# A change to a kernel

A Trainium2 kernel in raw Bass. Each change is traced through the code before it is run; then its result is given, and at the end why.

## The inputs

From the reference program:

~~~python
D_MODEL = 1024
BATCH = 1
SEQ = 512
DEPTH = 2
CHUNK = 64
Q_BLOCK = 128
DSA_Q_BLOCK = 64
ROPE_THETA = 10000.0
HEAD_DIM = 64
LN_EPS = 1e-5
DIFF_HEADS = 4
DIFF_V_DIM = 2 * HEAD_DIM
DSA_HEADS = 8
IDX_HEADS = 4
DSA_TOPK_MAX = 256
IDX_W_SCALE = (IDX_HEADS * HEAD_DIM) ** -0.5
FOX_HEADS = 8
N_BRANCH = 3
BRANCH_WIDTH = 512
N_EXPERTS = 32
N_GROUPS = 4
EXPERTS_PER_GROUP = N_EXPERTS // N_GROUPS
TOP_K = 2
D_EXPERT = 512
MOE_BLOCK = 128
DEEPNORM_ALPHA = (2 * DEPTH) ** 0.25
DEEPNORM_BETA = (8 * DEPTH) ** -0.25
DIFF_QK_WIDTH = DIFF_HEADS * 2 * HEAD_DIM
DIFF_V_WIDTH = DIFF_HEADS * DIFF_V_DIM
DSA_WIDTH = DSA_HEADS * HEAD_DIM
IDX_Q_WIDTH = IDX_HEADS * HEAD_DIM
FOX_WIDTH = FOX_HEADS * HEAD_DIM
IN_SPLITS = (DIFF_QK_WIDTH, DIFF_QK_WIDTH, DIFF_V_WIDTH,
             DSA_WIDTH, DSA_WIDTH, DSA_WIDTH,
             IDX_Q_WIDTH, HEAD_DIM, IDX_HEADS,
             FOX_WIDTH, FOX_WIDTH, FOX_WIDTH, FOX_HEADS,
             N_BRANCH * D_MODEL)
def setup_inputs(seed: int = 0) -> dict:
    key = jax.random.key(seed)
    ks = jax.random.split(key, 20)
    def nrm(k, shape, scale):
        return jax.random.normal(k, shape, jnp.float32) * scale
    x = nrm(ks[0], (BATCH, SEQ, D_MODEL), 1.0)
    offset = jax.random.randint(ks[1], (BATCH, 1), 0, SEQ, dtype=jnp.int32)
    positions = offset + jnp.arange(SEQ, dtype=jnp.int32)[None, :]
    return {
        'x': x,
        'positions': positions,
        'ln_in_g': 1.0 + nrm(ks[2], (D_MODEL,), 0.02),
        'ln_in_b': nrm(ks[3], (D_MODEL,), 0.02),
        'w_in': nrm(ks[4], (DEPTH, D_MODEL, IN_WIDTH), D_MODEL ** -0.5),
        'b_forget': 3.0 + nrm(ks[5], (DEPTH, FOX_HEADS), 0.5),
        'diff_lam': nrm(ks[6], (DEPTH, 4, HEAD_DIM), 0.1),
        'diff_norm_g': 1.0 + nrm(ks[7], (DEPTH, DIFF_V_DIM), 0.02),
        'w_br': nrm(ks[8], (DEPTH, N_BRANCH, BRANCH_WIDTH, D_MODEL),
                    BRANCH_WIDTH ** -0.5 * DEEPNORM_BETA),
        'w_o': nrm(ks[9], (DEPTH, D_MODEL, D_MODEL), D_MODEL ** -0.5 * DEEPNORM_BETA),
        'ln1_g': 1.0 + nrm(ks[10], (DEPTH, D_MODEL), 0.02),
        'ln1_b': nrm(ks[11], (DEPTH, D_MODEL), 0.02),
        'w_router': nrm(ks[12], (D_MODEL, N_EXPERTS), D_MODEL ** -0.5),
        'b_router': nrm(ks[13], (N_EXPERTS,), 0.01),
        'w_gate': nrm(ks[14], (DEPTH, N_EXPERTS, D_MODEL, D_EXPERT), D_MODEL ** -0.5),
        'w_up': nrm(ks[15], (DEPTH, N_EXPERTS, D_MODEL, D_EXPERT), D_MODEL ** -0.5),
        'w_down': nrm(ks[16], (DEPTH, N_EXPERTS, D_EXPERT, D_MODEL),
                      D_EXPERT ** -0.5 * DEEPNORM_BETA),
        'ln2_g': 1.0 + nrm(ks[17], (DEPTH, D_MODEL), 0.02),
        'ln2_b': nrm(ks[18], (DEPTH, D_MODEL), 0.02),
    }
def setup_inputs(seed=0):
    import zlib
    import numpy as np
    out = dict(_drawn_inputs(seed))
    spreads = {}
    factors = {'diff_norm_g': 3.552}
    for name, (base, spread) in spreads.items():
        noise = np.random.default_rng([zlib.crc32(name.encode()), seed]).standard_normal(out[name].shape)
        drawn = base * np.exp(spread * noise) if base else spread * noise
        out[name] = __import__('jax').numpy.asarray(drawn.astype(out[name].dtype))
    for name, factor in factors.items():
        out[name] = (out[name] * factor).astype(out[name].dtype)
    return out
~~~

## The kernel

This version passes the check below. Parts that the changes do not touch are left out, as marked.

~~~python
import math
from contextlib import ExitStack
import numpy as np
import concourse.bass as bass
from concourse import mybir
ALU = mybir.AluOpType
ACT = mybir.ActivationFunctionType
AX = mybir.AxisListType
F32 = mybir.dt.float32
BF16 = mybir.dt.bfloat16
I32 = mybir.dt.int32
F32R = mybir.dt.float32r
U32 = mybir.dt.uint32
P = 128
T = 512
NT = T // P
D = 1024
KD = D // P
DEPTH = 2
# ... lines 20 to 40 left out
PAIRS = 4
NSTEP = PAIRS * NT
Q_ORDER = (0, 3, 1, 2)
CAP = 64
NOV = (2 * T - 1) // CAP
OVQ = (T - 1) // CAP
NBLK = NEXP + NOV
# ... lines 48 to 53 stand in the diff
UNIT = PIECE // 4
# ... lines 55 to 59 left out
    def __init__(self, book, name, sem, turns=NTURN):
        self.book, self.sem, self.turns = book, sem, turns
# ... lines 62 to 64 left out
        book.live[name] = self.n
    def tick(self, key=None, by=1):
        s = self.book.scope
        self.n[s] += by
        if key is not None:
            self.marks[key] = (s, self.n[s])
        return by
# ... lines 72 to 85 left out
    def at(self, key, l=0, i=NTURN - 1):
        s, n = self.marks.get(key, ("pre", 0))
        return self.value(s, n, l, i)
# ... lines 89 to 94 left out
        self.totals, self.marks, self.live, self.where, self.scope = {}, {}, {}, {}, "pre"
# ... lines 96 to 99 left out
class Bank:
    def __init__(self, book, b, tensor, full, read):
        self.t = tensor
        self.full = Signal(book, f"bank{b}", full)
        self.read = read
def trunk(nc, book, ins, out):
# ... lines 106 to 109 left out
    h_rows = nc.dram_tensor("h_rows", [T, D], F32).ap()
    y_halves = nc.dram_tensor("y_halves", [2 * T * 2, D // 2], F32).ap()
    with ExitStack() as ctx:
        def sb(name, shape, dt=F32):
            return ctx.enter_context(nc.sbuf_tensor(name, shape, dt))
        def signal(name, turns=NTURN):
            return Signal(book, name, ctx.enter_context(nc.semaphore(name)), turns)
        ps = ctx.enter_context(nc.psum_tensor("ps", [P, 8, 512], F32))
        bank = [Bank(book, b, ps[:, b, :], ctx.enter_context(nc.semaphore(f"bank{b}_full")),
                     ctx.enter_context(nc.semaphore(f"bank{b}_read"))) for b in range(8)]
        h = sb("h", [P, NT, D])
        with nc.sbuf_tensor("xslot", [P, XRING - RING, PIECE], F32) as xslot:
            pass
        hT_hi, hT_lo = sb("hT_hi", [P, KD, T], F32R), sb("hT_lo", [P, KD, T], F32R)
        w_hi, w_lo = sb("w_hi", [P, 2, UNIT], F32R), sb("w_lo", [P, 2, UNIT], F32R)
        ring = sb("ring", [P, RING, PIECE])
# ... lines 126 to 140 left out
        br = sb("br", [P, NEXP])
# ... lines 142 to 150 left out
        scr = sb("scr", [P, 18176])
        qT = scr[:, 0:2048].rearrange("p (b t) -> p b t", t=T)
        kT = scr[:, 2048:4096].rearrange("p (b t) -> p b t", t=T)
        v = scr[:, 4096:6144].rearrange("p (b t) -> p b t", t=T)
        yT = scr[:, 6144:10240].rearrange("p (b t) -> p b t", t=T)
        iqT = scr[:, 6144:7168].rearrange("p (b t) -> p b t", t=T)
        ikT = scr[:, 7168:7680]
        oT = scr[:, 10240:12288].rearrange("p (b t) -> p b t", t=T)
        pbuf = scr[:, 12288:14336].rearrange("p (n j k) -> p n j k", n=2, j=2)
# ... lines 160 to 166 stand in the diff
        relu = [scr[:, 14336:14848], scr[:, 14848:15360]]
        ffx, ffe = scr[0:8, 15360:15872], scr[0:8, 15872:16384]
        lamv = scr[:, 7680:7936].rearrange("p (a d) -> p a d", d=HD)
        score3 = sb("score3", [P, T])
# ... lines 171 to 199 left out
        both = scr[:, RT + 816:RT + 880].bitcast(BF16).rearrange("p (t e) -> p t e", e=NEXP)
# ... lines 201 to 230 left out
        idle = ctx.enter_context(nc.semaphore("idle"))
# ... lines 232 to 260 left out
        p_ready = signal("p_ready")
# ... lines 262 to 267 stand in the diff
        rows_written = signal("rows_written")
# ... lines 269 to 289 left out
        pieces = ["idx"]
# ... lines 291 to 297 stand in the diff
            return slots[slot].rearrange("p (k c) -> p k c", k=k0)
        IDX_W, IWT, FFT = 424, 32, 64
        idx_cols = ring[:, in_slot["idx"], 0:KD * IDX_W].rearrange("p (k c) -> p k c", c=IDX_W)
        units = [(name, q) for name in pieces if name[1:] != "br" and name[:2] != "wo" for q in range(4)]
        unit_no = {unit: n for n, unit in enumerate(units)}
        def raw_unit(name, q):
            w = cols(in_slot[name])
# ... lines 305 to 320 left out
        def wait_unit_used(eng, name, q, l):
# ... lines 322 to 324 left out
            else:
                b = book.where.get(key, 0)
                eng.wait_ge(bank[b].full.sem, bank[b].full.at(key, l))
        last_reader = {"wo0": ("m", NT - 1, 1), "wo1": ("m", NT - 1, 1)}
# ... lines 329 to 335 stand in the diff
            return Q_ORDER[n % NT]
        def tok(t):
            return slice(t * P, (t + 1) * P)
        with nc.Block() as block:
            def over_load(sp, one, j, b):
                sp.wait_ge(over_y.sem, over_y.value("over", 0, 0, b))
                alone(sp)
                e = sp.value_load(sched[0:1, bass.ds(j + 1, 1)], min_val=0, max_val=NEXP - 1)
                for s, w in enumerate((w_gate, w_up, w_down)):
                    src = w[one, bass.ds(e, 1)].rearrange("o q p c -> p (o q c)")
                    sp.dma_start(ring[:, s, :], src).then_inc(over_w.sem, over_w.tick(by=16))
                sp.wait_ge(over_y.sem, over_y.value("over", 1, 0, b))
                alone(sp)
            def alone(eng):
                eng.sem_inc(idle, 1)
# ... lines 351 to 354 left out
            def overflow(eng, l, body):
# ... lines 356 to 358 left out
                before = eng.snap(blocks_before[eng.engine], min_val=0, max_val=NOV * DEPTH)
# ... lines 360 to 367 left out
            def _(sp):
                book.scope = "pre"
                sp.dma_start(r1.bitcast(I32), positions[0].partition_broadcast(P)).then_inc(
                    pos_land.sem, pos_land.tick("all", 16))
                sp.dma_start(cf[:, :], c_f32).then_inc(pos_land.sem, pos_land.tick("all", 16))
                sp.dma_start(h[:, :, :], x[0].rearrange("(t p) d -> p t d", p=P)).then_inc(
                    x_land.sem, x_land.tick("all", 16))
                for src, dst in ((c_bf16, cb[:, :]),
# ... lines 376 to 379 left out
                    sp.dma_start(dst, src).then_inc(const_land.sem, const_land.tick("all", 16))
                count_blocks(sp)
                with sp.Fori(0, DEPTH) as l:
                    book.scope = "layer"
                    one = bass.ds(l, 1)
                    def multiplied(key, i=NTURN - 1):
                        b = book.where.get(key, 0)
                        sp.wait_ge(bank[b].full.sem, bank[b].full.at(key, l, i))
                        alone(sp)
                    def released(name):
                        if name in last_reader:
                            multiplied(last_reader[name])
                        else:
                            sp.wait_ge(lo_ready.sem, lo_ready.at((name, 3), l))
# ... lines 394 to 400 stand in the diff
                                    (b_forget[one, :].rearrange("o c -> c o"), b_f[FFT:FFT + 8, :]),
                                    (diff_lam[one].rearrange("o a d -> (o a d)").partition_broadcast(P),
                                     lamv[:, :, :].rearrange("p a d -> p (a d)")),
# ... lines 404 to 411 stand in the diff
                                     (w_in[one, :, COL["ik"]:COL["iw"] + 32].rearrange("o (k p) c -> p (o k) c", p=P),
# ... lines 413 to 415 left out
                        elif name[1:] == "br":
                            parts = [(w_br[one, WBR[name[0]]].rearrange("o (k p) c -> p (o k) c", p=P), cols(s, KB))]
                        elif name[:2] == "wo":
# ... lines 419 to 423 left out
                        for src, dst in parts:
                            sp.dma_start(dst, src).then_inc(land[s].sem, land[s].tick(name, 16))
                    def expert_piece(n, key, e):
                        s, m = expert_slot(n // 3, n % 3), n % 3
                        src = (w_gate, w_up, w_down)[m][one, e].rearrange("o q p c -> p (o q c)")
                        sp.dma_start(slots[s], src).then_inc(land[s].sem, land[s].tick(key, 16))
# ... lines 430 to 437 stand in the diff
                    with sp.Fori(0, NTURN - 1) as i:
                        book.scope = "pair"
                        for n in range(3 * EPT):
                            used(n, i)
                            after = n + XRING
                            expert_piece(after % (3 * EPT), None, bass.ds(i * EPT + after // 3, 1))
                    book.scope = "tail"
                    for n in range(3 * EPT - XRING):
                        used(n)
                        after = n + XRING
# ... lines 448 to 451 left out
                    sp.wait_ge(got_used.sem, got_used.at(0, l))
                    alone(sp)
            @block.tensor
            def _(pe):
                mm = nc.tensor.matmul
                turn = {"pj": 0}
                def free(b, l=0, i=0):
                    pe.wait_ge(bank[b].read, bank[b].full.now(l, i))
                def filled(ins, b, key):
                    book.where[key] = b
                    ins.then_inc(bank[b].full.sem, bank[b].full.tick(key))
                def in_sbuf(b, key, l=0, i=NTURN - 1):
                    pe.wait_ge(bank[b].read, bank[b].full.at(key, l, i))
# ... lines 465 to 477 left out
                def split_product(out, a, b, first, last):
                    mm(out, a[0], b[1], start=first, stop=False)
                    mm(out, a[1], b[0], start=False, stop=False)
                    return mm(out, a[0], b[0], start=False, stop=last)
                def unit(name, q, l):
                    pe.wait_ge(lo_ready.sem, lo_ready.at((name, q), l))
                    parts = [unit_part(part, name, q) for part in (w_hi, w_lo)]
                    return lambda k, c=slice(None): [part[:, k, c] for part in parts]
                def hT(k, c=slice(None)):
                    return hT_hi[:, k, c], hT_lo[:, k, c]
                def project(key, l, name, q, b=None):
                    if b is None:
                        b = turn["pj"] % 4
                        turn["pj"] += 1
                    w = unit(name, q, l)
                    free(b, l)
                    for k in range(KD):
                        ins = split_product(bank[b].t, w(k), hT(k), k == 0, k == KD - 1)
                    filled(ins, b, key)
# ... lines 497 to 529 left out
                def queries_keys_values(br, l):
# ... lines 531 to 534 left out
                    first = turn["pj"]
                    turn["pj"] += NT
                    for q in range(4):
                        w = unit(name, q, l)
                        for t in range(NT):
                            b = (first + t) % 4
                            if q == 0:
                                free(b, l)
                            for k in range(2):
                                ins = split_product(bank[b].t, hT(2 * q + k, tok(t)), w(k), q + k == 0, q + k == 4)
                            if q == 3:
                                filled(ins, b, (name, t))
                        if q < 3:
                            ins.then_inc(unit_used.sem, unit_used.tick((name, q)))
# ... lines 549 to 557 stand in the diff
                        pe.wait_ge(keep_ready.sem, keep_ready.at("keep", l))
                    for t in range(NT):
                        in_sbuf(book.where[(br + "v", t)], (br + "v", t), l)
                    def scores(n):
                        p, t = n // NT, tile_of(n)
                        W = width(t)
                        part = br != "s" or t == 0
                        for j in range(2):
                            free(2 * (n % 2) + j, l)
# ... lines 567 to 570 left out
                        for j in range(2):
                            b = 2 * (n % 2) + j
                            o = bank[b].t
                            if br == "f":
                                mm(o[:, 0:W], pick[:, 2 * p + j:2 * p + j + 1].to_broadcast([CROWS, P]), c_parts[:, 0:W], start=False, stop=True)
                            if not part:
                                ins = mm(o[:, 0:W], identb, keep[:, (t - 1) * T:(t - 1) * T + W], start=False,
                                         stop=True)
                            else:
                                ins = mm(o[:, t * P:W], identb, causal_mask if br == "f" else chunk_mask,
                                         start=False, stop=True, skip_group_check=True)
                            filled(ins, b, ("score", br, n, j))
                    def turn_probs(n):
# ... lines 584 to 601 stand in the diff
                        else:
                            for j in range(2):
                                in_sbuf(4 + j, ("pt", br, n, j), l)
                                for k in range(t + 1):
                                    ins = mm(bank[b].t[j * HD:(j + 1) * HD, 0:P],
                                             v[:, k, (2 * p + j) * HD:(2 * p + j + 1) * HD],
                                             ptb[:, n % 2, j * 512 + k * P:j * 512 + (k + 1) * P],
# ... lines 609 to 615 stand in the diff
                        if n < NSTEP:
# ... lines 617 to 640 stand in the diff
                    landed("wo1", l)
                    for t in range(NT):
                        for half in range(2):
                            b = 4 + (2 * t + half) % 4
                            free(b, l)
                            for k in range(KD):
                                w = cols(in_slot["wo0" if k < KB else "wo1"], KB)
                                ins = mm(bank[b].t, yT[:, k, tok(t)], w[:, k % KB, half * 512:(half + 1) * 512],
                                         start=(k == 0), stop=(k == KD - 1))
# ... lines 650 to 717 left out
                def expert_turn(l, i):
                    def piece_landed(e, m):
                        s, n = expert_slot(e, m), 3 * e + m
                        pe.wait_ge(land[s].sem, land[s].at(("first", n % XRING), l) + i * land[s].total["pair"]
# ... lines 722 to 751 left out
                book.scope = "pre"
                pe.wait_ge(const_land.sem, const_land.at("all"))
                transpose_h("ln0")
                pe.wait_ge(wr_ready.sem, wr_ready.at("wr"))
                for b in range(4, 8):
                    pe.sem_inc(bank[b].full.sem, bank[b].full.tick())
                    pe.sem_inc(bank[b].read, 1)
                pe.sem_inc(over_y.sem, over_y.tick())
                count_blocks(pe)
                with pe.Fori(0, DEPTH) as l:
                    book.scope = "layer"
                    for b in range(4):
                        pe.wait_ge(bank[b].read, bank[b].full.now(l))
# ... lines 765 to 777 left out
                    for b in range(8):
                        pe.wait_ge(bank[b].read, bank[b].full.now(l))
# ... lines 780 to 782 left out
            def _(act):
                rope_n = [0]
                split = [0]
                def filled(b, key, l=0, i=NTURN - 1):
                    act.wait_ge(bank[b].full.sem, bank[b].full.at(key, l, i))
                def in_sbuf(b, key, l=0, i=NTURN - 1):
                    act.wait_ge(bank[b].read, bank[b].full.at(key, l, i))
                def copy(dst, b, src, scale=1.0):
                    nc.scalar.activation(dst, src, ACT.Copy, scale=scale).then_inc(bank[b].read, 1)
# ... lines 792 to 799 left out
                def split_to(last, l):
                    while split[0] <= unit_no[last]:
                        name, q = units[split[0]]
                        s = in_slot[name]
                        act.wait_ge(land[s].sem, land[s].at(name, l))
                        if split[0] >= 2:
                            wait_unit_used(act, *units[split[0] - 2], l)
                        nc.scalar.activation(unit_part(w_hi, name, q), raw_unit(name, q), ACT.Copy).then_inc(
                            hi_ready.sem, hi_ready.tick((name, q)))
                        split[0] += 1
                def take_z(key, l, scale=1.0, after=None):
                    r = rope_n[0]
                    rope_n[0] += 1
                    b = book.where.get(key, 0)
# ... lines 814 to 816 left out
                    copy(z[r % 2], b, bank[b].t, scale)
                    in_sbuf(b, key, l)
# ... lines 819 to 822 left out
                def take_projections(br, l):
# ... lines 824 to 830 stand in the diff
                            split_to(units[unit_no[key] + 1], l)
                            sc = SCALE if what == "q" else 1.0
                            if br == "f":
                                b = book.where.get(key, 0)
                                filled(b, key, l)
                                copy((qT if what == "q" else kT)[:, n, :], b, bank[b].t, sc)
                            else:
                                take_z(key, l, sc)
                    split_to((br + "v", 3), l)
                    for t in range(NT):
                        b = book.where.get((br + "v", t), 0)
                        filled(b, (br + "v", t), l)
# ... lines 843 to 855 stand in the diff
                                                     bias=neg_max[n % 2][:, j:j + 1],
# ... lines 857 to 870 stand in the diff
                                                     accum_out=ssq[m % 2]).then_inc(ssq_ready.sem, ssq_ready.tick(m))
                            else:
# ... lines 873 to 891 stand in the diff
                nc.scalar.activation(cos, z[1], ACT.Sin).then_inc(act_seq.sem, act_seq.tick("trig"))
                take_hT("ln0")
                act.wait_ge(const_land.sem, const_land.at("all"))
                nc.scalar.activation(wr_hi[:, 0:KD * NEXP], wr, ACT.Copy).then_inc(wr_hi_ready.sem, wr_hi_ready.tick("wr"))
                count_blocks(act)
                with act.Fori(0, DEPTH) as l:
# ... lines 898 to 907 left out
                    for t in range(1, NT):
                        for hd in range(IDX_H):
# ... lines 910 to 912 left out
                            nc.scalar.activation(relu[m % 2][:, 0:width(t)], bank[hd].t[:, 0:width(t)],
                                                 ACT.Relu).then_inc(bank[hd].read, 1)
# ... lines 915 to 927 left out
                    nc.scalar.activation(affT, bank[4].t[0:NEXP, :], ACT.Sigmoid).then_inc(
# ... lines 929 to 959 left out
            def _(dve):
# ... lines 961 to 965 left out
                def filled(b, key, l=0, i=NTURN - 1):
                    dve.wait_ge(bank[b].full.sem, bank[b].full.at(key, l, i))
                def in_sbuf(b, key, l=0, i=NTURN - 1):
                    dve.wait_ge(bank[b].read, bank[b].full.at(key, l, i))
                def split_to(last, l):
                    while split[0] <= unit_no[last]:
                        name, q = units[split[0]]
                        dve.wait_ge(hi_ready.sem, hi_ready.at((name, q), l))
                        V.tensor_tensor(unit_part(w_lo, name, q), raw_unit(name, q),
                                        unit_part(w_hi, name, q).bitcast(F32), ALU.subtract).then_inc(
                            lo_ready.sem, lo_ready.tick((name, q)))
                        split[0] += 1
                def take_hT(key, t, l):
                    for half in range(2):
                        b = 2 * (t % 2) + half
                        dst = slice(4 * half, 4 * half + 4), tok(t)
                        dve.wait_ge(hT_hi_ready.sem, hT_hi_ready.at((key, t, half), l))
                        V.tensor_tensor(hT_lo[:, dst[0], dst[1]], bank[b].t.rearrange("p (k c) -> p k c", c=P),
                                        hT_hi[:, dst[0], dst[1]].bitcast(F32), ALU.subtract).then_inc(bank[b].read, 1)
# ... lines 985 to 1010 left out
                def rope(r, key, src_key, dst, l):
# ... lines 1012 to 1016 left out
                    V.tensor_tensor(dst, r1, r2, ALU.add).then_inc(roped.sem, roped.tick(("n", r)))
# ... lines 1018 to 1034 left out
                def forget_sums(l):
# ... lines 1036 to 1043 left out
                    for part in range(3):
# ... lines 1045 to 1048 left out
                        V.tensor_copy(c_parts[32 * part:32 * part + 8, :], c_part).then_inc(
                            cum_ready.sem, cum_ready.tick("cum"))
                        dve.wait_ge(cum_ready.sem, cum_ready.now(l))
                def pick_keys(l, n, last):
                    for m in range(n, last):
                        t, r = 1 + m // (TOPK // 8), m % (TOPK // 8)
                        alone(dve)
                        link(V.max(top8, score[t]), l)
                        alone(dve)
                        link(V.match_replace(score[t], top8, score[t], TAKEN), l)
                        if r == TOPK // 8 - 1:
                            V.tensor_scalar(keep[:, (t - 1) * T:(t - 1) * T + width(t)], score[t], 0.5 * TAKEN, NEG,
                                            ALU.is_gt, ALU.mult).then_inc(keep_ready.sem, keep_ready.tick("keep"))
                def lambdas(l):
                    dve.wait_ge(lam_exp.sem, lam_exp.at("lam", l))
                    link(V.tensor_tensor(lamw[:, 6:7], lamw[:, 5:6], lamw[:, 4:5], ALU.subtract), l)
                    V.tensor_tensor(neg_lam, lamw[:, 6:7], laminit[:, 0:1], ALU.subtract).then_inc(
# ... lines 1066 to 1071 stand in the diff
                        filled(b, ("score", br, n, 0), l)
                        filled(b + 1, ("score", br, n, 1), l)
                        V.tensor_reduce(neg_max[n % 2], ps[:, b:b + 2, 0:W], AX.X, ALU.max, negate=True).then_inc(
                            max_ready.sem, max_ready.tick((br, n)))
                    def normalise(n):
# ... lines 1077 to 1080 left out
                        in_sbuf(b, ("score", br, n, 0), l)
                        in_sbuf(b + 1, ("score", br, n, 1), l)
# ... lines 1083 to 1092 left out
                    def take_probs(n):
# ... lines 1094 to 1103 stand in the diff
                                               ALU.mult).then_inc(bank[b].read, 1)
                    for n in range(NSTEP + 3):
                        if n < NSTEP:
                            row_max(n)
                        if 1 <= n < NSTEP + 1:
                            normalise(n - 1)
                        if br != "d" and 2 <= n < NSTEP + 2:
# ... lines 1111 to 1133 stand in the diff
                            b = 4 + (2 * t + half) % 4
                            filled(b, ("m", t, half), l)
                            hh = h[:, t, half * 512:(half + 1) * 512]
                            V.scalar_tensor_tensor(hh, hh, ALPHA, bank[b].t, ALU.mult, ALU.add).then_inc(
                                bank[b].read, 1)
                            in_sbuf(b, ("m", t, half), l)
                    return source
                def route(l):
# ... lines 1142 to 1146 left out
                    V.tensor_copy(aff, bank[6].t[:, 0:P].rearrange("p (t e) -> p t e", e=NEXP)).then_inc(bank[6].read, 1)
# ... lines 1148 to 1202 left out
                    V.tensor_copy(cum, bank[5].t[:, P:P + NEXP]).then_inc(bank[5].read, 1)
# ... lines 1204 to 1247 left out
                def indices(l):
# ... lines 1249 to 1254 left out
                    V.scalar_tensor_tensor(y_at, at, half_less, empty, ALU.add, ALU.add).then_inc(bank[5].read, 1)
# ... lines 1256 to 1290 left out
                V.tensor_tensor(wr_lo[:, 0:KD * NEXP], wr, wr_hi[:, 0:KD * NEXP].bitcast(F32), ALU.subtract).then_inc(
                    wr_ready.sem, wr_ready.tick("wr"))
                for part in (wr_hi, wr_lo):
                    V.memset(part[:, KD * NEXP:WRW].bitcast(F32), 0.0).then_inc(wr_ready.sem, wr_ready.tick("wr"))
# ... lines 1295 to 1298 left out
                with dve.Fori(0, DEPTH) as l:
# ... lines 1300 to 1310 left out
                    V.tensor_scalar(ffx, bank[b_iw].t[FFT:FFT + 8, :], b_f[FFT:FFT + 8, 0:1], None, ALU.add).then_inc(
                        bank[b_iw].read, 1)
                    filled(6, "iw", l)
                    V.tensor_copy(iw[:, :, :], bank[6].t[:, 0:NT * IDX_H].rearrange("p (t c) -> p t c", c=IDX_H)).then_inc(
                        bank[6].read, 1)
                    in_sbuf(6, "iw", l)
# ... lines 1317 to 1321 left out
                        lam_prod.sem, lam_prod.tick("lam"))
# ... lines 1323 to 1329 stand in the diff
                        if br_ != "f":
                            for what, dst in (("q", qT), ("k", kT)):
                                for n in range(KB):
                                    split_to(units[unit_no[br_ + what, n] + 2], l)
                                    rope(r, (br_ + what, n), (br_ + what, n), dst[:, n, :], l)
                                    r += 1
                            split_to((br_ + "g0", 1), l)
# ... lines 1337 to 1342 left out
                    def rows(e, i=0):
                        n = e % 2
                        filled(n, ("x", e), l, i)
                        V.tensor_copy(xT[n], bank[n].t.rearrange("p (k c) -> p k c", c=C)).then_inc(bank[n].read, 1)
                    rows(0)
                    with dve.Fori(0, NTURN) as i:
                        book.scope = "pair"
                        def hidden(e):
# ... lines 1351 to 1353 left out
                            V.tensor_tensor(hid[n], act_g[n], bank[b].t[C:2 * C, :], ALU.mult).then_inc(bank[b].read, 1)
# ... lines 1355 to 1382 left out
            def _(pool):
# ... lines 1384 to 1406 left out
                def gather_rows(n, sig, key=None):
                    pool.indirect_dma_start(
                        out=xin[n], out_offset=None, in_=h_rows,
                        in_offset=bass.IndirectOffsetOnAxis(ap=x_now[n], axis=0),
                        bounds_check=T - 1, oob_is_err=False).then_inc(sig.sem, sig.tick(key, 16))
                def scatter_rows(n, sig, key=None):
                    pool.indirect_dma_start(
                        out=y_halves, out_offset=bass.IndirectOffsetOnAxis(ap=y_now[n], axis=0),
                        in_=ysb[n], in_offset=None,
                        bounds_check=4 * T - 1, oob_is_err=False).then_inc(sig.sem, sig.tick(key, 16))
# ... lines 1417 to 1426 left out
                with pool.Fori(0, DEPTH) as l:
                    book.scope = "layer"
                    for n in range(NSTEP):
# ... lines 1430 to 1434 left out
                        alone(pool)
# ... lines 1436 to 1442 stand in the diff
                    inverse_roots("ln1", l)
# ... lines 1444 to 1456 left out
                    with pool.Fori(0, NTURN) as i:
# ... lines 1458 to 1464 left out
                        def store(e):
                            n = e % 2
                            pool.wait_ge(bank[6 + n].read, bank[6 + n].full.at(("y", e), l, i))
# ... lines 1468 to 1521 left out
    for part in range(3):
# ... lines 1523 to 1541 left out
    book = Book()
# ... lines 1543 to 1552 left out
~~~

## The check

Each version is built for the chip and then run in the instruction-level simulator with its race detector on. The run must end, and the outputs must be finite and agree with the reference within bounds. A version can fail by a data race, a semaphore race, a deadlock, NaN or inf, wrong values, a read of memory that it has not written, or a refusal by the build. The simulator fills memory that was never written with NaN and refuses most reads of bytes that still belong to an earlier tile. The race detector takes semaphore waits and drains, with what follows from them, as order. Queue order serves between TensorE's matmuls and transposes, except in the row-tile case below; on another engine it does not order a compute instruction's write after an earlier compute instruction's read, whatever the distance. It also counts as data races, when nothing orders them, two engines on one PSUM bank and 32-partition quadrant, reads included; two matmuls from different row tiles of one tiling mode into one bank and quadrant; and two Pool instructions in which different Q7 cores both read or both write the same 16 partitions, the cores being counted from each operand's start partition. A wait on an engine's compute instruction covers its earlier compute instructions. Most reads of SBUF or PSUM bytes last written under another tensor's name are refused, padding included.

## Change 1, to the kernel above

~~~diff
--- before.py
+++ after.py
@@ -48,6 +48,7 @@
 EPT = 4
 NTURN = NEXP // EPT
 RING = 4
+MRING = 3
 XRING = RING + 2
 PIECE = 4096
 CROWS = 72
@@ -160,7 +161,7 @@
         z = [scr[:, 12288:12800], scr[:, 12800:13312]]
         r1, r2 = scr[:, 13312:13824], scr[:, 13824:14336]
         z_turned = [scr[:, 14336:14848], scr[:, 14848:15360]]
-        gate = [scr[:, 12288:12800], scr[:, 12800:13312]]
+        gate = ring[:, MRING, :].rearrange("p (c t) -> p c t", t=T)
         prod = scr[:, 13312:13824]
         ptb = scr[:, 14336:16384].rearrange("p (n w) -> p n w", n=2)
         wr = scr[:, 14336:14336 + KD * NEXP]
@@ -262,6 +263,7 @@
         ssq_ready = signal("ssq_ready")
         rms_ready = signal("rms_ready")
         y_ready = signal("y_ready")
+        gate_ready = signal("gate_ready")
         aff_ready = signal("aff_ready")
         hot_ready = signal("hot_ready")
         index_ready = signal("index_ready")
@@ -291,7 +293,7 @@
         for b in BRANCHES:
             pieces += [b + "q", b + "k", b + "v", b + "g0", b + "g1", b + "br"]
         pieces += ["wo0", "wo1"]
-        in_slot = {name: n % RING for n, name in enumerate(pieces)}
+        in_slot = {name: n % MRING for n, name in enumerate(pieces)}
         slots = [ring[:, s, :] for s in range(RING)]
         slots += [xslot[:, s, :] for s in range(XRING - RING)]
         def cols(slot, k0=KD):
@@ -329,7 +331,11 @@
         for b in BRANCHES:
             last_reader[b + "br"] = ("br", b, KD - 1)
         def expert_slot(e, m):
-            return (1, 2, 3, 0, 4, 5)[(3 * e + m) % XRING]
+            return (0, MRING, 1, 2, 4, 5)[(3 * e + m) % XRING]
+        def o_bank(br, n):
+            return (5, 7)[n % 2] if br == "d" else 7
+        def pt_bank(br, j):
+            return 4 if br == "d" else 4 + j
         def width(t):
             return (t + 1) * P
         def tile_of(n):
@@ -394,7 +400,7 @@
                             alone(sp)
                     for n, name in enumerate(pieces):
                         s = in_slot[name]
-                        if n == RING:
+                        if n == MRING:
                             sp.wait_ge(h_ready.sem, h_ready.start(l))
                             alone(sp)
                             for src, dst in (
@@ -404,8 +410,8 @@
                                     (c_lam[one, :].rearrange("o c -> (o c)").partition_broadcast(P), laminit[:, :]),
                                     (diff_norm_g[one, :].rearrange("o c -> (o c)").partition_broadcast(P), norm_g[:, :])):
                                 sp.dma_start(dst, src).then_inc(small_land.sem, small_land.tick("all", 16))
-                        if n >= RING:
-                            released(pieces[n - RING])
+                        if n >= MRING:
+                            released(pieces[n - MRING])
                         if name == "idx":
                             parts = [(w_in[one, :, COL["iq"]:COL["iw"]].rearrange("o (k p) c -> p (o k) c", p=P),
                                       idx_cols[:, :, 0:320]),
@@ -430,8 +436,11 @@
                     def used(n, i=NTURN - 1):
                         multiplied(("y", n // 3) if n % 3 == 2 else ("gu", n // 3), i)
                     for n in range(XRING):
-                        if n < RING:
+                        if expert_slot(n // 3, n % 3) < MRING:
                             released([p_ for p_ in pieces if in_slot[p_] == expert_slot(n // 3, n % 3)][-1])
+                        elif n < RING:
+                            sp.wait_ge(y_ready.sem, y_ready.at("y", l))
+                            alone(sp)
                         else:
                             multiplied("router")
                         expert_piece(n, ("first", n), slice(n // 3, n // 3 + 1))
@@ -549,9 +558,6 @@
                 def attention(br, l):
                     if br == "f":
                         pe.wait_ge(cum_ready.sem, cum_ready.at("cum", l))
-                        for t in range(NT):
-                            for what in "qk":
-                                in_sbuf(book.where[(br + what, t)], (br + what, t), l)
                     else:
                         pe.wait_ge(roped.sem, roped.at((br + "k", KB - 1), l))
                     if br == "s":
@@ -584,18 +590,27 @@
                         t = tile_of(n)
                         pe.wait_ge(p_ready.sem, p_ready.at((br, n), l))
                         for j in range(1 if br == "d" else 2):
-                            b = 4 + (n % 2 if br == "d" else j)
+                            b = pt_bank(br, j)
                             free(b, l)
                             for k in range(t + 1):
                                 ins = nc.tensor.transpose(bank[b].t[:, k * P:(k + 1) * P],
                                                           pbuf[:, n % 2, j, k * P:(k + 1) * P], ident)
                             filled(ins, b, ("pt", br, n, j))
+                    def gate_half(n):
+                        c, part = divmod(n, 2)
+                        w = unit(br + "g" + str(c // 4), c % 4, l)
+                        if part == 0:
+                            free(6, l)
+                        for k in range(part * KD // 2, (part + 1) * KD // 2):
+                            ins = split_product(bank[6].t, w(k), hT(k), k == 0, k == KD - 1)
+                        if part:
+                            filled(ins, 6, ("g", br, c))
                     def values(n):
                         p, t = n // NT, tile_of(n)
-                        b = 6 + n % 2
+                        b = o_bank(br, n)
                         free(b, l)
                         if br == "d":
-                            in_sbuf(4 + n % 2, ("pt", br, n, 0), l)
+                            in_sbuf(pt_bank(br, 0), ("pt", br, n, 0), l)
                             for k in range(t + 1):
                                 ins = mm(bank[b].t[:, 0:P], ptb[:, n % 2, k * P:(k + 1) * P], v[:, k, tok(p)],
                                          start=(k == 0), stop=(k == t))
@@ -609,7 +624,7 @@
                                              start=(k == 0), stop=(k == t))
                         filled(ins, b, ("o", br, n))
                     def turn_normed(n):
-                        b = 6 + n % 2
+                        b = o_bank(br, n)
                         free(b, l)
                         filled(nc.tensor.transpose(bank[b].t[:, 0:P], onorm[n % 2], ident), b, ("on", n))
                     for n in range(NSTEP + 4):
@@ -617,24 +632,24 @@
                             scores(n)
                         if 2 <= n < NSTEP + 2:
                             turn_probs(n - 2)
+                        if n < NSTEP:
+                            gate_half(n)
                         if 3 <= n < NSTEP + 3:
                             values(n - 3)
                         if br == "d" and n >= 4:
                             turn_normed(n - 4)
                 def gated_output(br, l):
-                    for n in (NSTEP - 2, NSTEP - 1):
-                        b = 6 + n % 2
+                    for n in ((NSTEP - 2, NSTEP - 1) if br == "d" else (NSTEP - 1,)):
+                        b = o_bank(br, n)
                         in_sbuf(b, ("on", n) if br == "d" else ("o", br, n), l)
                     landed(br + "br", l)
                     wb = cols(in_slot[br + "br"], KB)
                     for c in range(KD):
-                        b = c % 2
-                        project(("g", br, c), l, br + "g" + str(c // 4), c % 4, b)
-                        free(2 + b, l)
+                        free(c % 4, l)
                         for k in range(KB):
-                            ins = mm(bank[2 + b].t, wb[:, k, c * P:(c + 1) * P], oT[:, k, :], start=(k == 0),
+                            ins = mm(bank[c % 4].t, wb[:, k, c * P:(c + 1) * P], oT[:, k, :], start=(k == 0),
                                      stop=(k == KB - 1))
-                        filled(ins, 2 + b, ("br", br, c))
+                        filled(ins, c % 4, ("br", br, c))
                 def output(l):
                     pe.wait_ge(y_ready.sem, y_ready.at("y", l))
                     landed("wo0", l)
@@ -824,7 +839,7 @@
                     if br != "f":
                         for c in (KD - 2, KD - 1):
                             before = BRANCHES[BRANCHES.index(br) - 1]
-                            in_sbuf(2 + c % 2, ("br", before, c), l)
+                            in_sbuf(c % 4, ("br", before, c), l)
                     for what in "qk":
                         for n in range(KB):
                             key = (br + what, n)
@@ -843,13 +858,14 @@
                         copy(v[:, t, :], b, bank[b].t)
                     split_to((br + "g0", 1), l)
                 def attention(br, l):
+                    first = unit_no[br + "g0", 0]
                     for n in range(NSTEP + 4):
                         if n < NSTEP:
                             W = width(tile_of(n))
                             act.wait_ge(max_ready.sem, max_ready.at((br, n), l))
                             if n >= 2:
                                 for j in range(1 if br == "d" else 2):
-                                    filled(4 + (n % 2 if br == "d" else j), ("pt", br, n - 2, j), l)
+                                    filled(pt_bank(br, j), ("pt", br, n - 2, j), l)
                             for j in range(2):
                                 b = 2 * (n % 2) + j
                                 nc.scalar.activation(pbuf[:, n % 2, j, 0:W], bank[b].t[:, 0:W], ACT.Exp,
@@ -857,14 +873,17 @@
                                                      accum_out=psum_row[n % 2][:, j:j + 1]).then_inc(bank[b].read, 1)
                         if 2 <= n < NSTEP + 2:
                             m = n - 2
-                            b = 4 + (m % 2 if br == "d" else 0)
+                            b = pt_bank(br, 0)
                             filled(b, ("pt", br, m, 0), l)
                             if m >= 2:
-                                filled(6 + m % 2, ("o", br, m - 2), l)
+                                filled(o_bank(br, m - 2), ("o", br, m - 2), l)
                             copy(ptb[:, m % 2, 0:width(tile_of(m))], b, bank[b].t[:, 0:width(tile_of(m))])
+                        if n < NSTEP and n % 2:
+                            filled(6, ("g", br, n // 2), l)
+                            copy(gate[:, n // 2, :], 6, bank[6].t)
                         if 3 <= n < NSTEP + 3:
                             m = n - 3
-                            b = 6 + m % 2
+                            b = o_bank(br, m)
                             filled(b, ("o", br, m), l)
                             if br == "d":
                                 nc.scalar.activation(bank[b].t[:, P:2 * P], bank[b].t[:, 0:P], ACT.Square,
@@ -873,19 +892,20 @@
                                 copy(oT[:, m // NT, tok(tile_of(m))], b, bank[b].t[:, 0:P])
                         if br == "d" and n >= 4:
                             m = n - 4
-                            b = 6 + m % 2
+                            b = o_bank(br, m)
                             filled(b, ("on", m), l)
                             copy(oT[:, m // NT, tok(tile_of(m))], b, bank[b].t[:, 0:P])
+                        if n < NSTEP and n % 2:
+                            split_to(units[first + min(n // 2 + 2, KD - 1)], l)
                 def gates(br, l):
                     first = unit_no[br + "g0", 0]
+                    in_sbuf(6, ("g", br, KD - 1), l)
+                    alone(act)
                     for c in range(KD):
-                        b = c % 2
-                        split_to(units[min(first + c + 1, len(units) - 1)], l)
-                        filled(b, ("g", br, c), l)
-                        if c >= 2:
-                            in_sbuf(2 + b, ("br", br, c - 2), l)
-                        nc.scalar.activation(gate[b], bank[b].t, ACT.Sigmoid).then_inc(bank[b].read, 1)
-                    split_to(units[min(first + KD + 1, len(units) - 1)], l)
+                        nc.scalar.activation(gate[:, c, :], gate[:, c, :], ACT.Sigmoid).then_inc(
+                            gate_ready.sem, gate_ready.tick((br, c)))
+                        if c in (1, 3):
+                            split_to(units[min(first + KD + c // 2, len(units) - 1)], l)
                 book.scope = "pre"
                 act.wait_ge(angle_ready.sem, angle_ready.at("angles"))
                 nc.scalar.activation(sin, z[0], ACT.Sin).then_inc(act_seq.sem, act_seq.tick())
@@ -1066,6 +1086,7 @@
                         dve_seq.sem, dve_seq.tick())
                     link(V.tensor_scalar(norm_g[:, :], norm_g[:, :], laminit[:, 1:2], None, ALU.mult), l)
                 def attention(br, l):
+                    first = unit_no[br + "g0", 0]
                     def row_max(n):
                         W = width(tile_of(n))
                         b = 2 * (n % 2)
@@ -1094,10 +1115,10 @@
                         W = width(tile_of(n))
                         filled(5, ("pt", br, n, 1), l)
                         if n >= 2:
-                            filled(6 + n % 2, ("o", br, n - 2), l)
+                            filled(o_bank(br, n - 2), ("o", br, n - 2), l)
                         V.tensor_copy(ptb[:, n % 2, 512:512 + W], bank[5].t[:, 0:W]).then_inc(bank[5].read, 1)
                     def head_norm(n):
-                        b = 6 + n % 2
+                        b = o_bank(br, n)
                         dve.wait_ge(rms_ready.sem, rms_ready.at(n, l))
                         filled(b, ("o", br, n), l)
                         V.scalar_tensor_tensor(onorm[n % 2], bank[b].t[:, 0:P], rms[n % 2], norm_g[:, :], ALU.mult,
@@ -1111,23 +1132,25 @@
                             take_probs(n - 2)
                         if br == "d" and n >= 3:
                             head_norm(n - 3)
+                        if 2 <= n < NSTEP and n % 2 == 0:
+                            split_to(units[first + min(n // 2 + 1, KD - 1)], l)
                 def gated_sum(br, l):
                     first = unit_no[br + "g0", 0]
                     for c in range(KD):
-                        b = c % 2
-                        split_to(units[min(first + c + 1, len(units) - 1)], l)
+                        b = c % 4
                         if br == "f":
-                            pick_keys(l, 24 + 3 * c, 27 + 3 * c)
-                        in_sbuf(b, ("g", br, c), l)
-                        filled(2 + b, ("br", br, c), l)
+                            pick_keys(l, 32 + 2 * c, 34 + 2 * c)
+                        dve.wait_ge(gate_ready.sem, gate_ready.at((br, c), l))
+                        filled(b, ("br", br, c), l)
                         dst = yT[:, c, :] if br == BRANCHES[0] else prod
-                        V.tensor_tensor(dst, gate[b], bank[2 + b].t, ALU.mult).then_inc(bank[2 + b].read, 1)
-                        in_sbuf(2 + b, ("br", br, c), l)
+                        V.tensor_tensor(dst, gate[:, c, :], bank[b].t, ALU.mult).then_inc(bank[b].read, 1)
+                        in_sbuf(b, ("br", br, c), l)
                         if br != BRANCHES[0]:
                             V.tensor_tensor(yT[:, c, :], yT[:, c, :], prod, ALU.add).then_inc(
                                 y_ready.sem, y_ready.tick("y"))
                             dve.wait_ge(y_ready.sem, y_ready.now(l))
-                    split_to(units[min(first + KD + 1, len(units) - 1)], l)
+                        if c in (2, 4):
+                            split_to(units[min(first + KD + c // 2 - 1, len(units) - 1)], l)
                 def mixer_rows(l):
                     def source(t):
                         for half in range(2):
@@ -1323,7 +1346,7 @@
                     forget_sums(l)
                     lambdas(l)
                     for m in range(12):
-                        pick_keys(l, 2 * m, 2 * m + 2)
+                        pick_keys(l, 8 * m // 3, 8 * (m + 1) // 3)
                         split_to(units[unit_no["fq", 2] + m], l)
                     r = 3
                     for br_ in BRANCHES:
@@ -1436,7 +1459,7 @@
                         G.tensor_tensor(rms[n % 2], rms_t[n % 2], m_half, ALU.pow).then_inc(
                             rms_ready.sem, rms_ready.tick(n))
                     for n in (NSTEP - 2, NSTEP - 1):
-                        b = 6 + n % 2
+                        b = o_bank("s", n)
                         pool.wait_ge(bank[b].full.sem, bank[b].full.at(("o", "s", n), l))
                         alone(pool)
                     norm_params("ln1", ln1_g, ln1_b, l)
~~~

### Trace

1. Hunks, in order.
 - MRING=3. `gate` moves from `scr` to ring slot 3 as [P, 8, 512].
 - New signal `gate_ready`; `in_slot` is taken mod 3.
 - `expert_slot` order becomes (0,3,1,2,4,5). `o_bank` and `pt_bank` are new.
 - SP: small loads at n==3, release distance 3, slot 3 gated on `y_ready`.
 - PE: f-branch q/k waits dropped; `gate_half` in bank 6; probability and value banks moved; `gated_output` uses banks c%4.
 - ACT: matching banks, raw gate copy, splits inside attention, sigmoids in `gates`.
 - DVE: matching banks, splits inside attention, `gated_sum` on `gate_ready`, new pick ranges.
 - Pool: final waits use `o_bank("s", n)`.

2. Gate space and slots. 8*512 = 4096 = PIECE, so `gate` fills slot 3 exactly and adds no SBUF. Pieces are idx 0, fq 1, fk 2, fv 0, fg0 1, fg1 2, fbr 0, dq 1, and so on to sbr 0 (n=18), wo0 1, wo1 2. None is in slot 3. `over_load` writes `ring[:, s, :]` for s=0..2 only.

3. Release of pieces. fv (n=3) waits `lo_ready` of ("idx",3); the units list includes idx. fg0 waits fq, fg1 waits fk, fbr waits fv, dq waits fg0's unit 3, dk waits fg1's, dv waits ("br","f",7). `lo_ready` comes from DVE after `hi_ready`, so both raw readers are finished. Can SP stall for ever at dq? It needs DVE to split fg0 unit 3, which step 6 places inside attention f, and fg0, fg1 and fbr are issued before dq. No cycle.

4. Expert loads. n=0: slot 0, last piece sbr, `last_reader` ("br","s",7). n=1: slot 3, `elif n < RING`, waits `y_ready.at("y")`. n=2: slot 1, wo0. n=3: slot 2, wo1. n=4,5: router. The last "y" tick is the c=7 add of the last branch, issued after the DVE product that reads `gate[:, 7, :]`, and a wait on a compute instruction covers earlier compute instructions of the engine. ACT's sigmoids precede it through `gate_ready`. Slot 3 is therefore free when overwritten. 3*EPT=12 is a multiple of 6, so slots repeat in the pair loop.

5. Dropped waits. f's qT and kT are written by ACT `copy`. Does PE still know they have landed? The loop `in_sbuf(book.where[(br + "v", t)], ...)` stays for all t, and the v copies are ACT instructions after the q/k copies. A wait on them covers the earlier ones. Closed.

6. Splits during attention.
 - ACT and DVE enter with g units 0 and 1 split: for f, DVE's last m=11 reaches fq+2+11 = fq+13, which is g0 unit 1.
 - ACT at odd n splits first+min(n//2+2,7): n=1 gives 2, n=3 gives 3, n=11 gives 7, n=13 and 15 nothing.
 - DVE at even n splits first+min(n//2+1,7): n=2 gives 2, n=12 gives 7.
 - PE needs unit c at n=2c. DVE supplies it at the end of iteration 2c-2, ACT at the end of 2c-3. ACT's buffer reuse needs gate c-2, filled by PE at 2c-3.
 - Trip c=2: ACT n=1 waits ("g",0) from PE n=1; DVE n=2; PE n=4. Trip c=7: ACT 11, DVE 12, PE 14.
 - DVE iteration 2c-2 needs PE `scores(2c-2)` and, outside d, `turn_probs(2c-4)`, which PE issues before its gate half in iteration 2c-2. No cycle.
 - Both halves of unit c read the same `w_hi`/`w_lo` slot. It is rewritten only after the second half fills, because `filled(ins, 6, ("g", br, c))` is on part 1.

7. Bank 6. Part 0 does `free(6)` and k=0..3 with start at k==0; part 1 does k=4..7 with stop at 7. Other matmuls between them use banks 0-5 and 7, so no start clears these bits. ACT copies c at n=2c+1, and PE `free(6)` at 2c+2 needs only that. That copy waits before ACT's `("o", m)` wait of the same iteration, so nothing circular arises.

8. Banks in d. pt uses bank 4 alone: PE `turn_probs(m)` needs ACT's copy of m-1, made in ACT iteration m+1, while PE is in m+2. ACT iteration m+1 needs pt(m-1) and o(m-3), both from PE iterations up to m+1. Values use 5/7: o(n), the DVE read, on(n), the ACT copy. PE iteration k does values(k-3); the previous user on(k-5) was made in k-1 and copied in ACT iteration k-1. Each full tick still has one read tick.

9. Banks in f and s. pt 4/5, o always 7. values(k-3) needs ACT's copy of o(k-4), made in ACT iteration k-1. The `ptb` reuse waits `filled(o_bank(br, m - 2), ("o", br, m - 2))`, a PE fill from iteration m+1, before ACT's m+2. Closed. `gated_output` waits n=15 on bank 7, which covers 14; for d both 5 and 7. Pool's waits name bank 7 with matching keys.

10. `gates`. ACT reads what ACT copied: `in_sbuf(6, ("g", br, KD - 1), l)` waits the completion of the last copy, covering all eight. Sigmoids are in place on separate columns, SBUF fp32, legal for ScalarE. DVE takes gate_ready (br,c), then bank c%4; PE at c=4 needs DVE's read of c=0. The product has one PSUM input.

11. Next branch's writes. ACT's raw copies for d overwrite f's gates. Before them, `take_projections` waits `in_sbuf(c % 4, ("br", before, c), l)` for c=6,7, banks 2 and 3, matching PE's new banks; the DVE product c=7 covers all earlier gate reads. In the next layer, the slot was last read by expert matmuls and ACT's copies follow later PE fills. `prod` overlaps `pbuf`, whose PE readers precede the awaited "br" fill.

12. Splits in gated_sum. ACT c=1 gives first+8, c=3 gives first+9; DVE c=2 gives first+8, c=4 gives first+9. The old end state was also first+9. The data is dq, whose load needs fg0's unit 3, split in attention. unit_used for first+8 is ("g",6), done. The last branch is clamped to a finished unit.

13. Picks. 8*m//3 runs 0..2, 2..5, up to 32 at m=12 without a gap; then 32+2c..34+2c reaches 48, the old 24+3*8 total. Every pick keeps its order. Tile 2's `keep` is written before attention f instead of after; the lines that place `keep` are left out, though tile 1's part was already written there.

14. Small loads at n==3 still follow `h_ready.start(l)` and precede the idx release; only fv moves behind them. fv's consumer comes after the index work, so no circle forms.

15. Weighing. No race, cycle or mismatched count appears. The riskiest new access is ACT's copy into `gate` in slot 3, shared by branches and by expert DMAs. It closes through `in_sbuf(c % 4, ("br", before, c), l)` and `sp.wait_ge(y_ready.sem, y_ready.at("y", l))`. The residual risk sits in omitted lines, such as the placement of `keep`. The forecast is a pass.

Verdict before the run: it passes the check (chance of passing: 84 in 100).

### Result

The version passed the check.

## Why change 1 passed

A near version failed with a data race:

~~~text
PsumBankConflict: PSUM bank conflict (core 0): PE WRITE(ps) and the earlier Activation READ(ps) both use PSUM bank 7, partitions 0-31, and nothing orders them: the earlier instruction is Activation instruction #85 and engine PE is only synchronized with Activation instructions through #84.
Prior Instruction I-5119 : ACT Activation wait:S[bank8_full]>=R[Activation_tmp_5116] out=[dt.float32@scr_set+10240:[[18176, 128], [1, 128]]] in=[dt.float32@ps_set+3584:[[4096, 128], [1, 128]], 0, 1, 0] func=ActivationFunctionType.Copy  update:S[bank8_read]++1
[cut]
~~~

From that version to this one (the hunks that bear on the fault; 9 others are left out):

~~~diff
--- before.py
+++ after.py
@@ -119,8 +119,4 @@
         bank = [Bank(book, b, ps[:, b, :], ctx.enter_context(nc.semaphore(f"bank{b}_full")),
                      ctx.enter_context(nc.semaphore(f"bank{b}_read"))) for b in range(8)]
-        OB = 8
-        bank += [Bank(book, OB + n, ps[:, 7, n * 256:(n + 1) * 256],
-                      ctx.enter_context(nc.semaphore(f"bank{OB + n}_full")),
-                      ctx.enter_context(nc.semaphore(f"bank{OB + n}_read"))) for n in range(2)]
         h = sb("h", [P, NT, D])
         with nc.sbuf_tensor("xslot", [P, XRING - RING, PIECE], F32) as xslot:
@@ -337,4 +333,8 @@
         def expert_slot(e, m):
             return (0, MRING, 1, 2, 4, 5)[(3 * e + m) % XRING]
+        def o_bank(br, n):
+            return (5, 7)[n % 2] if br == "d" else 7
+        def pt_bank(br, j):
+            return 4 if br == "d" else 4 + j
         def width(t):
             return (t + 1) * P
@@ -591,5 +591,5 @@
                         pe.wait_ge(p_ready.sem, p_ready.at((br, n), l))
                         for j in range(1 if br == "d" else 2):
-                            b = 4 + (n % 2 if br == "d" else j)
+                            b = pt_bank(br, j)
                             free(b, l)
                             for k in range(t + 1):
@@ -608,8 +608,8 @@
                     def values(n):
                         p, t = n // NT, tile_of(n)
-                        b = OB + n % 2
+                        b = o_bank(br, n)
                         free(b, l)
                         if br == "d":
-                            in_sbuf(4 + n % 2, ("pt", br, n, 0), l)
+                            in_sbuf(pt_bank(br, 0), ("pt", br, n, 0), l)
                             for k in range(t + 1):
                                 ins = mm(bank[b].t[:, 0:P], ptb[:, n % 2, k * P:(k + 1) * P], v[:, k, tok(p)],
~~~

The tightest place is the output bank, because gate projections now hold bank 6. The values results must share what remains.

The near version made two `Bank` objects from `ps[:, 7, n * 256:(n + 1) * 256]`, each with its own semaphores. Its `free(b, l)` in `values` therefore checked only one half. The message shows an Activation copy from `ps_set+3584` (7*512) into `scr_set+10240`, which is o(0) going to `oT`. PE was synchronized only through Activation #84, while that read is #85. The PE write is likely `values(1)` into the other half; the message does not name it.

The rule is in the message and in the Trainium skill's PSUM page: two engines collide per physical bank and 32-partition quadrant, even at disjoint columns.

Here `o_bank` returns `(5, 7)[n % 2] if br == "d" else 7`, so one semaphore pair covers each physical bank. Outside d, `free(7)` before `values(k-3)` waits for ACT's copy of o(k-4). In d, `pt_bank` keeps the transposes in bank 4, so bank 5 is free for alternate outputs, and o(n) and on(n) use it in turn through the same `free`.

On a chip. No chip run of this version is shown, and a pass in the simulator leaves that open.

The trace in hindsight. The forecast was right. Steps 7, 8 and 9 decided it: bank 6 is released by the gate copy, d alternates 5 and 7, and f and s serialize on 7. Step 6 leaves out d's `head_norm`, which waits for `values(2c-5)` in PE iteration 2c-2; that needs only gate unit c-1, so no cycle follows. The pass settles, for the simulator, the doubt in step 13 about writing tile 2's `keep` earlier. Steps 2, 3, 4, 11 and 12 took the branch order f, d, s from left-out lines, and step 13's `keep` placement also rests on them.

To carry over. When a change gives PSUM results a new bank or splits one bank into parts, check that every engine's wait before a write covers the last read anywhere in that physical bank and quadrant, not only in its own columns.
